# A change to a kernel

A Trainium2 kernel in Tile. Each change is traced through the code before it is run; then its result is given, and at the end why.

## The inputs

From the reference program:

~~~python
D_MODEL = 2048
BATCH = 1
SEQ = 256
DEPTH = 2
N_MIXERS = 2
ATT_GROUPS = ((128, 1), (512, 4), (2048, 16))
N_GROUPS = len(ATT_GROUPS)
HEAD_DIM = 128
HEADS_PER_GROUP = D_MODEL // HEAD_DIM
ATT_WIDTH = HEADS_PER_GROUP * HEAD_DIM
A_IN_COLS = 3 * N_GROUPS * ATT_WIDTH + ATT_WIDTH
BLOCK = 128
N_BUCKETS = 32
MAX_DISTANCE = 2048
CONV_WIDTH = 31
CONV_CH = D_MODEL
B_IN_COLS = 3 * CONV_CH
EPS = 1e-6
N_A = (DEPTH + 1) // 2
N_B = DEPTH // 2
kernel_name = "hybrid_dilated_attn_conformer_conv"
_drawn_inputs = setup_inputs
def setup_inputs(seed: int = 0) -> dict:
    key = jax.random.key(seed)
    ks = jax.random.split(key, 16)
    f32 = jnp.float32
    nrm = lambda k, shape, scale: jax.random.normal(k, shape, f32) * scale
    return {
        "x": nrm(ks[0], (BATCH, SEQ, D_MODEL), 1.0),
        "norm_g": 1.0 + nrm(ks[1], (DEPTH, D_MODEL), 0.02),
        "rel_bias": nrm(ks[2], (N_BUCKETS, N_GROUPS * HEADS_PER_GROUP), 0.3),
        "a_w_in": nrm(ks[3], (N_A, D_MODEL, A_IN_COLS), D_MODEL ** -0.5),
        "a_q_gain": 1.0 + nrm(ks[4], (N_A, N_GROUPS, HEAD_DIM), 0.02),
        "a_k_gain": 1.0 + nrm(ks[5], (N_A, N_GROUPS, HEAD_DIM), 0.02),
        "a_w_out": nrm(ks[6], (N_A, ATT_WIDTH, D_MODEL), ATT_WIDTH ** -0.5),
        "b_w_in": nrm(ks[7], (N_B, D_MODEL, B_IN_COLS), D_MODEL ** -0.5),
        "b_b_in": nrm(ks[8], (N_B, B_IN_COLS), 0.02),
        "b_conv_w": nrm(ks[9], (N_B, CONV_WIDTH, CONV_CH), CONV_WIDTH ** -0.5),
        "b_conv_b": nrm(ks[10], (N_B, CONV_CH), 0.02),
        "b_ln_g": 1.0 + nrm(ks[11], (N_B, CONV_CH), 0.02),
        "b_ln_b": nrm(ks[12], (N_B, CONV_CH), 0.02),
        "b_w_out": nrm(ks[13], (N_B, CONV_CH, D_MODEL), CONV_CH ** -0.5),
        "b_b_out": nrm(ks[14], (N_B, D_MODEL), 0.02),
    }
def setup_inputs(seed=0):
    import zlib
    import numpy as np
    out = dict(_drawn_inputs(seed))
    spreads = {}
    factors = {'norm_g': 4.993,
     'a_q_gain': 8.0,
     'a_k_gain': 8.0,
     'b_b_in': 5.621,
     'b_conv_b': 11.226,
     'b_ln_g': 28.649,
     'b_ln_b': 28.76,
     'b_b_out': 23.864}
    for name, (base, spread) in spreads.items():
        noise = np.random.default_rng([zlib.crc32(name.encode()), seed]).standard_normal(out[name].shape)
        drawn = base * np.exp(spread * noise) if base else spread * noise
        out[name] = __import__('jax').numpy.asarray(drawn.astype(out[name].dtype))
    for name, factor in factors.items():
        out[name] = (out[name] * factor).astype(out[name].dtype)
    return out
~~~

## The kernel

This version passes the check below.

~~~python
import math
from contextlib import ExitStack
import numpy as np
import concourse.bass as bass
import concourse.tile as tile
from concourse import mybir
from concourse.masks import make_identity
from concourse._compat import with_exitstack
F32 = mybir.dt.float32
F32R = mybir.dt.float32r
AF = mybir.ActivationFunctionType
ALU = mybir.AluOpType
AX = mybir.AxisListType
P = 128
D = 2048
S = 256
KT = D // P
NH = 16
NG = 3
DILATION = (1, 4, 16)
WINDOW = (128, 512, 2048)
NSET = 8
CG = 5
TAPS = 31
EPS = 1e-6
NEG = -1.0e30
N_BUCKETS = 32
MAX_DISTANCE = 2048
V_G0, V_G1, V_QG, V_KG, V_BIN = 0, 16, 32, 35, 38
V_CB, V_LG, V_LB, V_BO, V_CW = 86, 102, 118, 134, 150
V_N = V_CW + KT * TAPS
V_HEAD = V_BIN
@with_exitstack
def hybrid_kernel(ctx: ExitStack, tc: tile.TileContext, x_perm, x_nat, vecs, rel, onehot, maskrow,
                  w_in, w_out, v_in, v_out, out):
    nc = tc.nc
    cpool = ctx.enter_context(tc.tile_pool(name="cpool", bufs=1))
    wpool = ctx.enter_context(tc.tile_pool(name="wpool", bufs=5))
    bpool = ctx.enter_context(tc.tile_pool(name="bpool", bufs=1))
    dram = ctx.enter_context(tc.tile_pool(name="dram", bufs=1, space=bass.MemoryType.DRAM))
    psum = ctx.enter_context(tc.tile_pool(name="psum", bufs=1, space=bass.MemoryType.PSUM))
    ctx.enter_context(tc.manual_schedule())
    def bank(tag, name, bufs):
        return psum.tile([P, 512], F32, tag=tag, name=name, bufs=bufs)
    def acc_tile(name):
        return bank("acc", name, 4)
    def t_tile(name):
        return bank("t", name, 2)
    N_A = NSET * CG * 8
    N_WO = N_A + 2 * KT
    N_VI = N_WO + 6 * KT
    N_ALL = N_VI + 2 * KT
    LEAD = 3
    steps = {}
    def at(n, fn, *args):
        steps.setdefault(n, []).append((fn, args))
    units, z_next = [], 0
    for j in range(KT):
        units += [2 * j, 2 * j + 1]
        if j % 2 and z_next < 8:
            units.append(32 + z_next)
            z_next += 1
    units += [32 + j for j in range(z_next, KT)]
    def source(n):
        if n < N_A:
            return w_in[n]
        if n < N_WO:
            return w_out[n - N_A]
        if n < N_VI:
            return v_in[2 * units[(n - N_WO) // 2] + (n - N_WO) % 2]
        return v_out[n - N_VI]
    def low_engine(n):
        if n < N_WO + 6:
            return nc.vector
        if n < N_VI - 3:
            return nc.gpsimd
        return (nc.gpsimd, nc.vector)[n % 2]
    staged = {}
    def stage(n, parts=1):
        raw = wpool.tile([P, 1024], F32, tag="raw", name=f"raw{n}")
        hi = wpool.tile([P, 1024], F32R, tag="hi", name=f"hi{n}")
        lo = wpool.tile([P, 1024], F32R, tag="lo", name=f"lo{n}")
        for p in range(parts):
            sl = slice(p * 1024 // parts, (p + 1) * 1024 // parts)
            nc.sync.dma_start(raw[:, sl], source(n)[:, sl])
            nc.scalar.copy(hi[:, sl], raw[:, sl])
            low_engine(n).tensor_tensor(lo[:, sl], raw[:, sl], hi[:, sl].bitcast(F32), op=ALU.subtract)
        staged[n] = hi, lo
    vec = cpool.tile([P, V_N], F32, name="vec")
    ident = cpool.tile([P, P], F32, name="ident")
    ones = cpool.tile([P, 1], F32, name="ones")
    nhalf = cpool.tile([P, 4], F32, name="nhalf")
    nc.gpsimd.memset(ones, 1.0)
    nc.gpsimd.memset(nhalf, -0.5)
    def rsqrt_mean(dst, src, count, n):
        nc.gpsimd.tensor_scalar(dst, src, 1.0 / count, EPS, op0=ALU.mult, op1=ALU.add)
        nc.gpsimd.tensor_tensor(dst, dst, nhalf[:, :n], op=ALU.pow)
    xh = bpool.tile([P, KT, S], F32R, tag="xh", name="xh")
    xl = bpool.tile([P, KT, S], F32R, tag="xl", name="xl")
    yh = bpool.tile([P, NH, S], F32R, tag="yh", name="yh")
    yl = bpool.tile([P, NH, S], F32R, tag="yl", name="yl")
    ph1 = ExitStack()
    apool = ph1.enter_context(tc.tile_pool(name="apool", bufs=1))
    r0 = cpool.tile([P, 2], F32, name="r0")
    nr0 = cpool.tile([P, 2], F32, name="nr0")
    gqk = cpool.tile([P, NG], F32, name="gqk")
    ssx = apool.tile([P, S], F32, name="ssx")
    def load_x(c):
        xr = apool.tile([P, 2, S], F32, tag=("sc", "pr")[c % 2], name=f"xr{c}", bufs=2)
        nc.sync.dma_start(xr, x_perm[:, c * 2:(c + 1) * 2, :])
        if c == 0:
            nc.sync.dma_start(vec[:, :V_HEAD], vecs[:, :V_HEAD])
        for i in range(2):
            k = c * 2 + i
            g0 = vec[:, V_G0 + k:V_G0 + k + 1]
            nc.scalar.activation(xh[:, k, :], xr[:, i, :], AF.Copy, scale=g0)
            nc.vector.scalar_tensor_tensor(xl[:, k, :], xr[:, i, :], g0, xh[:, k, :].bitcast(F32),
                                           op0=ALU.mult, op1=ALU.subtract)
        sq = apool.tile([P, 2, S], F32, tag="sq", name=f"xsq{c}", bufs=2)
        nc.gpsimd.tensor_tensor(sq, xr, xr, op=ALU.mult)
        if c == 0:
            nc.gpsimd.tensor_tensor(ssx, sq[:, 0], sq[:, 1], op=ALU.add)
        else:
            nc.gpsimd.tensor_tensor(sq[:, 0], sq[:, 0], sq[:, 1], op=ALU.add)
            nc.gpsimd.tensor_tensor(ssx, ssx, sq[:, 0], op=ALU.add)
    def token_sums(ps, c0, src):
        for b in range(2):
            nc.tensor.matmul(ps[:, c0 + b:c0 + b + 1], lhsT=src[:, b * P:(b + 1) * P], rhs=ones, start=True, stop=True)
    def first_norm():
        ps = t_tile("ps_r0")
        token_sums(ps, 0, ssx)
        st = cpool.tile([P, 2], F32, name="st_r0")
        nc.vector.tensor_copy(st, ps[:, :2])
        rsqrt_mean(r0, st, D, 2)
        nc.gpsimd.tensor_scalar(nr0, r0, -1.0, 0.0, op0=ALU.mult, op1=ALU.add)
        nc.vector.scalar_tensor_tensor(gqk, vec[:, V_QG:V_QG + NG], P ** -0.5, vec[:, V_KG:V_KG + NG],
                                       op0=ALU.mult, op1=ALU.mult)
        nc.sync.dma_start(vec[:, V_HEAD:], vecs[:, V_HEAD:])
    btab = dram.tile([NH, 4096], F32, name="btab")
    brow = {}
    def bias_load(f):
        if f == 0:
            brow["rb"] = apool.tile([N_BUCKETS, NG * NH], F32, name="rb")
            nc.sync.dma_start(brow["rb"], rel)
            brow["oh"] = apool.tile([N_BUCKETS, 1024], F32, tag="bt", name="oh", bufs=2)
            brow["row"] = apool.tile([NH, 1024], F32, tag="bt", name="row", bufs=2)
        nc.sync.dma_start(brow["oh"], onehot[:, f * 1024:(f + 1) * 1024])
        nc.sync.dma_start(brow["row"], bass.AP(tensor=maskrow.tensor, offset=maskrow.offset + f * 1024,
                                               ap=[[0, NH], [1, 1024]]))
    def bias_rows(f, half):
        ps = t_tile(f"ps_b{f}_{half}")
        for g, c0, c1 in (((0, 0, 512),), ((1, 0, 256), (2, 256, 512)))[half]:
            nc.tensor.matmul(ps[:NH, c0:c1], lhsT=brow["rb"][:, g * NH:(g + 1) * NH],
                             rhs=brow["oh"][:, half * 512 + c0:half * 512 + c1], start=True, stop=True)
        row = brow["row"][:, half * 512:(half + 1) * 512]
        nc.vector.tensor_tensor(row, ps[:NH, :], row, op=ALU.add)
    def bias_store(f):
        nc.sync.dma_start(btab[:, f * 1024:(f + 1) * 1024], brow["row"])
    for f in range(4):
        at(8 + 6 * f, bias_load, f)
        at(10 + 6 * f, bias_rows, f, 0)
        at(11 + 6 * f, bias_rows, f, 1)
        at(12 + 6 * f, bias_store, f)
    biases = {}
    def load_bias(head):
        bt = apool.tile([P, 2, 512], F32, tag="bt", name=f"bt{head}", bufs=2)
        base = btab[:, :]
        for f in range(4):
            src = bass.AP(tensor=base.tensor, offset=base.offset + head * 4096 + f * 1024,
                          ap=[[1, 64], [128, 8], [1, 64]])
            p0 = (f % 2) * 64
            nc.sync.dma_start(bt[p0:p0 + 64, f // 2, :].rearrange("p (s i) -> p s i", s=8), src)
        biases[head] = bt
    acc_a = {}
    def project(n):
        hi, lo = staged.pop(n)
        cg, kc = divmod(n, 8)
        if kc == 0:
            acc_a[cg] = [acc_tile(f"acc{cg}_{b}") for b in range(2)]
        acc = acc_a[cg]
        for i in range(2):
            k = kc * 2 + i
            wh, wl = hi[:, i * 512:(i + 1) * 512], lo[:, i * 512:(i + 1) * 512]
            for b in range(2):
                sl = slice(b * P, (b + 1) * P)
                nc.tensor.matmul(acc[b], lhsT=xh[:, k, sl], rhs=wh, start=k == 0, stop=False)
                nc.tensor.matmul(acc[b], lhsT=xl[:, k, sl], rhs=wh, start=False, stop=False)
                nc.tensor.matmul(acc[b], lhsT=xh[:, k, sl], rhs=wl, start=False, stop=k == KT - 1)
    class Set:
        pass
    sets = [Set() for _ in range(NSET)]
    for hs in range(NSET):
        sets[hs].qk, sets[hs].qn, sets[hs].rq, sets[hs].pq, sets[hs].pp = {}, {}, {}, {}, {}
        sets[hs].hs = hs
    def qk_sums(hs, g):
        acc = acc_a[hs * CG + g]
        for b in range(2):
            n = f"{hs}_{g}_{b}"
            sq = apool.tile([P, 4, P], F32, tag="sq", name=f"sq{n}", bufs=2)
            nc.scalar.activation(sq, acc[b].rearrange("p (c d) -> p c d", c=4), AF.Square, scale=r0[:, b:b + 1])
            ss = apool.tile([P, 4], F32, tag="ss", name=f"ss{n}", bufs=2)
            nc.vector.tensor_reduce(ss, sq, op=ALU.add, axis=AX.X)
            rq = apool.tile([P, 4], F32, tag="rq", name=f"rq{n}", bufs=2)
            rsqrt_mean(rq, ss, P, 4)
            nc.gpsimd.tensor_scalar(rq, rq, r0[:, b:b + 1], 0.0, op0=ALU.mult, op1=ALU.add)
            sets[hs].rq[g, b] = rq
    def qk_norm(hs, g):
        acc = acc_a.pop(hs * CG + g)
        for b in range(2):
            qn = apool.tile([P, 4, P], F32, tag="qn", name=f"qn{hs}_{g}_{b}", bufs=2)
            nc.vector.tensor_tensor(qn, acc[b].rearrange("p (c d) -> p c d", c=4),
                                    sets[hs].rq[g, b][:, :, None].to_broadcast([P, 4, P]), op=ALU.mult)
            sets[hs].qn[g, b] = qn
    def qk_turn(hs, g, b):
        ps = t_tile(f"psq{hs}_{g}_{b}").rearrange("p (c d) -> p c d", c=4)
        qn = sets[hs].qn.pop((g, b))
        for c in range(4):
            nc.tensor.transpose(ps[:, c, :], qn[:, c, :], ident)
        sets[hs].pq[g, b] = ps
    def qk_split(hs, g, b):
        if b == 0:
            qh = apool.tile([P, 4, S], F32R, tag="qh", name=f"qh{hs}_{g}", bufs=3)
            ql = apool.tile([P, 4, S], F32R, tag="ql", name=f"ql{hs}_{g}", bufs=3)
            sets[hs].qk[g] = qh, ql
        qh, ql = sets[hs].qk[g]
        ps = sets[hs].pq.pop((g, b))
        sl = slice(b * P, (b + 1) * P)
        nc.scalar.copy(qh[:, 0:2, sl], ps[:, 0:2])
        nc.scalar.activation(qh[:, 2:4, sl], ps[:, 2:4], AF.Copy, scale=gqk[:, g:g + 1])
        nc.vector.tensor_tensor(ql[:, 0:2, sl], ps[:, 0:2], qh[:, 0:2, sl].bitcast(F32), op=ALU.subtract)
        nc.vector.scalar_tensor_tensor(ql[:, 2:4, sl], ps[:, 2:4], gqk[:, g:g + 1],
                                       qh[:, 2:4, sl].bitcast(F32), op0=ALU.mult, op1=ALU.subtract)
    def v_split(hs, part, width):
        acc = acc_a[hs * CG + 3 + part]
        out_ = []
        for b in range(2):
            vh = apool.tile([P, width], F32R, tag=f"vh{part}", name=f"vh{hs}_{part}_{b}", bufs=2)
            vl = apool.tile([P, width], F32R, tag=f"vl{part}", name=f"vl{hs}_{part}_{b}", bufs=2)
            nc.scalar.activation(vh, acc[b][:, :width], AF.Copy, scale=r0[:, b:b + 1])
            nc.vector.scalar_tensor_tensor(vl, acc[b][:, :width], r0[:, b:b + 1], vh.bitcast(F32),
                                           op0=ALU.mult, op1=ALU.subtract)
            out_.append((vh, vl))
        if part == 0:
            sets[hs].v01 = out_
        else:
            sets[hs].v2 = out_
    def z_take(hs):
        acc = acc_a.pop(hs * CG + 4)
        sets[hs].zs = []
        for b in range(2):
            zs = apool.tile([P, S], F32, tag="zs", name=f"zs{hs}_{b}", bufs=2)
            nc.scalar.activation(zs, acc[b][:, 256:512], AF.Copy, scale=r0[:, b:b + 1])
            sets[hs].zs.append(zs)
    def z_gate(hs):
        for b in range(2):
            zs = sets[hs].zs[b]
            e = apool.tile([P, S], F32, tag="e", name=f"e{hs}_{b}", bufs=2)
            nc.scalar.activation(e, zs, AF.Exp, scale=-1.0)
            nc.vector.tensor_scalar(e, e, 1.0, None, op0=ALU.add)
            nc.vector.reciprocal(e, e)
            nc.vector.tensor_tensor(zs, zs, e, op=ALU.mult)
    class Unit:
        pass
    def scores(u):
        u.sl = slice(u.b * P, (u.b + 1) * P)
        u.ps = bank("s", f"s{u.n}", 1)
        for g, (c0, c1, ks) in enumerate(((0, 256, slice(0, S)), (256, 384, u.sl), (384, 512, u.sl))):
            qh, ql = u.set.qk[g]
            h = u.h
            nc.tensor.matmul(u.ps[:, c0:c1], lhsT=qh[:, h, u.sl], rhs=qh[:, 2 + h, ks], start=True, stop=False)
            nc.tensor.matmul(u.ps[:, c0:c1], lhsT=qh[:, h, u.sl], rhs=ql[:, 2 + h, ks], start=False, stop=False)
            nc.tensor.matmul(u.ps[:, c0:c1], lhsT=ql[:, h, u.sl], rhs=qh[:, 2 + h, ks], start=False, stop=True)
    def softmax(u):
        sc = apool.tile([P, 512], F32, tag="sc", name=f"sc{u.n}", bufs=2)
        u.m = apool.tile([P, 4], F32, tag="m", name=f"m{u.n}", bufs=4)
        nc.vector.tensor_tensor(sc.rearrange("p (s i) -> p s i", s=8), u.ps.rearrange("p (s i) -> p s i", s=8),
                                biases[u.head][:, u.b, :].rearrange("p (s i) -> p s i", s=8)[:, :, ::-1], op=ALU.add)
        nc.vector.tensor_reduce(u.m[:, 1:2], sc, op=ALU.max, axis=AX.X, negate=True)
        u.pr = apool.tile([P, 4, P], F32, tag="pr", name=f"pr{u.n}", bufs=2)
        nc.scalar.activation(u.pr.rearrange("p a b -> p (a b)"), sc, AF.Exp, bias=u.m[:, 1:2], accum_out=u.m[:, 2:3])
    def weigh(u):
        nc.vector.reciprocal(u.m[:, 3:4], u.m[:, 2:3])
        pr = u.pr.rearrange("p a b -> p (a b)")
        nc.gpsimd.tensor_scalar(pr, pr, u.m[:, 3:4], 0.0, op0=ALU.mult, op1=ALU.add)
    def turn(u):
        u.pt = t_tile(f"pt{u.n}").rearrange("p (c q) -> p c q", c=4)
        for c in range(4):
            nc.tensor.transpose(u.pt[:, c, :], u.pr[:, c, :], ident)
    def split(u):
        if u.b == 0:
            u.set.pp[u.h] = apool.tile([P, 4, 4, P], F32R, tag="pp", name=f"pp{u.n}", bufs=1)
        pp = u.set.pp[u.h]
        hi, lo = pp[:, :, 1 + u.b, :], pp[:, :, 3 * u.b, :]
        nc.scalar.copy(hi, u.pt)
        nc.vector.tensor_tensor(lo, u.pt, hi.bitcast(F32), op=ALU.subtract)
    def values(st, h):
        pp, v01, v2 = st.pp.pop(h), st.v01, st.v2
        st.po = bank("o", f"o{st.hs}_{h}", 1)
        po = st.po
        cs = slice(h * P, (h + 1) * P)
        for i in range(2):
            vh, vl = v01[i]
            for n, (w, m) in enumerate(((vh, pp[:, i, 1:3, :]), (vh, pp[:, i, 0:4:3, :]), (vl, pp[:, i, 1:3, :]))):
                nc.tensor.matmul(po[:, P:3 * P], lhsT=w[:, cs], rhs=m, start=i == 0 and n == 0, stop=False,
                                 skip_group_check=True)
        for b in range(2):
            q0 = (1 + b) * P
            for i, ((vh, vl), col) in enumerate(((v01[b], 2 + h), (v2[b], h))):
                cs = slice(col * P, (col + 1) * P)
                nc.tensor.matmul(po[:, 2 * b * P:2 * (b + 1) * P], lhsT=vh[:, cs], rhs=pp[:, 2 + i, 2 * b:2 * b + 2, :],
                                 start=False, stop=False, skip_group_check=True)
                nc.tensor.matmul(po[:, q0:q0 + P], lhsT=vl[:, cs], rhs=pp[:, 2 + i, 1 + b, :],
                                 start=False, stop=i == 1, skip_group_check=True)
    def gated(st, h):
        po = st.po.rearrange("p (c q) -> p c q", c=4)
        xs = apool.tile([P, 2, P], F32, tag="xs", name=f"xs{st.hs}_{h}", bufs=1)
        st.y = apool.tile([P, 2, P], F32, tag="y", name=f"y{st.hs}_{h}", bufs=2)
        nc.scalar.copy(xs, po[:, 0:4:3, :])
        nc.vector.tensor_tensor(st.y, po[:, 1:3, :], xs, op=ALU.add)
        nc.vector.tensor_tensor(st.y, st.y, st.gz[:, h, :, :], op=ALU.mult)
    def y_split(st, h):
        head = 2 * st.hs + h
        src = st.y.rearrange("p b (f i) -> p (b f) i", f=2)
        hi = yh[:, head, :].rearrange("p (i f) -> p f i", f=4)
        lo = yl[:, head, :].rearrange("p (i f) -> p f i", f=4)
        nc.scalar.copy(hi, src)
        nc.vector.tensor_tensor(lo, src, hi.bitcast(F32), op=ALU.subtract)
    def z_turn(hs):
        sets[hs].pz = t_tile(f"pz{hs}").rearrange("p (h b q) -> p h b q", h=2, b=2)
        for h in range(2):
            for b in range(2):
                nc.tensor.transpose(sets[hs].pz[:, h, b, :], sets[hs].zs[b][:, h * P:(h + 1) * P], ident)
    def z_put(hs):
        sets[hs].gz = apool.tile([P, 2, 2, P], F32, tag="gz", name=f"gz{hs}", bufs=1)
        nc.scalar.copy(sets[hs].gz, sets[hs].pz)
    for hs in range(NSET):
        n0 = hs * CG * 8
        last = hs == NSET - 1
        for h in range(2):
            at(n0 + 34 + 2 * h, load_bias, 2 * hs + h)
        for g in range(NG):
            e = n0 + g * 8 + 7
            if e == 7:
                at(e + 1, first_norm)
                at(e + 2, qk_sums, hs, g)
            else:
                at(e + 1, qk_sums, hs, g)
            at(e + 3, qk_norm, hs, g)
            e += hs > 0 and g == 0
            at(e + 4, qk_turn, hs, g, 0)
            at(e + 5, qk_split, hs, g, 0)
            at(e + 5, qk_turn, hs, g, 1)
            at(e + 6, qk_split, hs, g, 1)
        at(n0 + 32, v_split, hs, 0, 512)
        e = n0 + 39
        at(e + 1 - last, v_split, hs, 1, 256)
        at(e + 1 - last, z_take, hs)
        at(e + 2, z_gate, hs)
        for i in range(4):
            u = Unit()
            u.set, u.h, u.b, u.head, u.n = sets[hs], i // 2, i % 2, 2 * hs + i // 2, f"{hs}_{i}"
            t = e + 1 + 2 * i if last else e + 3 + 3 * i
            for dt, fn in ((0, scores), (1, softmax), (2, weigh), (3, turn), (4, split)):
                at(t + dt, fn, u)
            if u.b == 1:
                at(t + 5, values, sets[hs], u.h)
                at(t + 6, gated, sets[hs], u.h)
                at(t + 7, y_split, sets[hs], u.h)
        at(e + 4 + 2 * last, z_turn, hs)
        at(e + 5 + 2 * last, z_put, hs)
    oacc = {}
    def project_out(n, n0, mh, ml, tag):
        hi, lo = staged.pop(n)
        m = n - n0
        if m < KT:
            if m == 0:
                oacc["w"] = [acc_tile(f"{tag}w{i}") for i in range(4)]
            for ct in range(8):
                acc = oacc["w"][ct // 2][:, (ct % 2) * S:(ct % 2 + 1) * S]
                wh, wl = hi[:, ct * P:(ct + 1) * P], lo[:, ct * P:(ct + 1) * P]
                nc.tensor.matmul(acc, lhsT=wh, rhs=mh[:, m, :], start=m == 0 and ct % 2 == 0, stop=False,
                                 skip_group_check=True)
                nc.tensor.matmul(acc, lhsT=wh, rhs=ml[:, m, :], start=False, stop=False, skip_group_check=True)
                nc.tensor.matmul(acc, lhsT=wl, rhs=mh[:, m, :], start=False, stop=m == KT - 1, skip_group_check=True)
                oacc[ct] = acc
        else:
            ct, half = 8 + (m - KT) // 2, m % 2
            if half == 0:
                oacc[ct] = acc_tile(f"{tag}{ct}")[:, :S]
            products(oacc[ct], hi, lo, half, mh, ml)
    def products(acc, hi, lo, half, mh, ml):
        for i in range(8):
            k = half * 8 + i
            wh, wl = hi[:, i * P:(i + 1) * P], lo[:, i * P:(i + 1) * P]
            nc.tensor.matmul(acc, lhsT=wh, rhs=mh[:, k, :], start=k == 0, stop=False)
            nc.tensor.matmul(acc, lhsT=wh, rhs=ml[:, k, :], start=False, stop=False)
            nc.tensor.matmul(acc, lhsT=wl, rhs=mh[:, k, :], start=False, stop=k == KT - 1)
    f = Set()
    def load_residual():
        f.x1 = bpool.tile([P, KT, S], F32, tag="xh", name="x1")
        for q in range(4):
            nc.sync.dma_start(f.x1[:, q * 4:(q + 1) * 4, :], x_nat[:, q * 4:(q + 1) * 4, :])
    def open_second():
        ph1.close()
        f.pool = ctx.enter_context(tc.tile_pool(name="fpool", bufs=1))
        f.hh = f.pool.tile([P, KT, S], F32R, name="hh")
        f.hl = f.pool.tile([P, KT, S], F32R, name="hl")
        f.gate = f.pool.tile([P, KT, S], F32, name="gate")
        f.d = bpool.tile([P, KT, S], F32, tag="xl", name="d")
        f.ss1 = f.pool.tile([P, S], F32, name="ss1")
        f.r1 = f.pool.tile([P, S], F32, name="r1")
        f.mu = f.pool.tile([P, S], F32, name="mu")
        f.usum = f.pool.tile([P, S], F32, name="usum")
        f.dsum = f.pool.tile([P, S], F32, name="dsum")
        f.qsum = f.pool.tile([P, S], F32, name="qsum")
    def residual(ct):
        nc.vector.tensor_tensor(f.x1[:, ct, :], oacc.pop(ct), f.x1[:, ct, :], op=ALU.add)
    def square_sum(ct):
        if ct == 0:
            nc.scalar.activation(f.ss1, f.x1[:, ct, :], AF.Square)
            return
        sq = f.pool.tile([P, S], F32, tag="sq1", name=f"sq1_{ct}", bufs=2)
        nc.scalar.activation(sq, f.x1[:, ct, :], AF.Square)
        (nc.vector if ct == KT - 1 else nc.gpsimd).tensor_tensor(f.ss1, f.ss1, sq, op=ALU.add)
    def h_split(ct):
        g1 = vec[:, V_G1 + ct:V_G1 + ct + 1]
        nc.scalar.activation(f.hh[:, ct, :], f.x1[:, ct, :], AF.Copy, scale=g1)
        nc.vector.scalar_tensor_tensor(f.hl[:, ct, :], f.x1[:, ct, :], g1, f.hh[:, ct, :].bitcast(F32),
                                       op0=ALU.mult, op1=ALU.subtract)
    at(N_A, load_residual)
    at(N_A + 14, open_second)
    for ct in range(KT):
        if ct < 8:
            at(N_A + KT - 1, residual, ct)
            at(N_A + KT + ct // 2, h_split, ct)
            at(N_A + KT + ct // 2, square_sum, ct)
        else:
            e = N_A + KT + 2 * (ct - 8) + 1
            at(e, residual, ct)
            at(e, h_split, ct)
            at(e, square_sum, ct)
    def spread(ps, c0, col):
        for b in range(2):
            nc.tensor.matmul(ps[:, c0 + b * P:c0 + (b + 1) * P], lhsT=col[:, b:b + 1].to_broadcast([P, P]), rhs=ident,
                             start=True, stop=True)
    def r1_sums():
        f.ps = acc_tile("ps_r1")
        token_sums(f.ps, 0, f.ss1)
        st = f.pool.tile([P, 2], F32, name="st_r1")
        nc.vector.tensor_copy(st, f.ps[:, :2])
        f.rc = f.pool.tile([P, 2], F32, name="rc_r1")
        rsqrt_mean(f.rc, st, D, 2)
    def r1_spread():
        spread(f.ps, S, f.rc)
        nc.scalar.copy(f.r1, f.ps[:, S:2 * S])
    at(N_WO, r1_sums)
    at(N_WO + 1, r1_spread)
    bacc_ = {}
    def project_b(n):
        hi, lo = staged.pop(n)
        i, half = divmod(n - N_WO, 2)
        if half == 0:
            bacc_[units[i]] = acc_tile(f"b{units[i]}")[:, :S]
        products(bacc_[units[i]], hi, lo, half, f.hh, f.hl)
    line = []
    HALF_J = 6
    clock = [0.0]
    def busy(us):
        clock[0] += us
    def run_line(now):
        clock[0] = max(clock[0], now)
        while line and clock[0] < now + 2.64:
            cost, fn, args = line.pop(0)[1:]
            fn(*args)
            busy(cost)
    def glu_gate(j):
        f.tg = f.pool.tile([P, S], F32, tag="tg", name=f"tg{j}", bufs=2)
        nc.vector.tensor_tensor(f.tg, bacc_.pop(2 * j + 1), f.r1, op=ALU.mult)
        bg = V_BIN + 16 + j
        nc.scalar.activation(f.tg, f.tg, AF.Sigmoid, bias=vec[:, bg:bg + 1])
        busy(0.34)
    def glu_value(j):
        f.ta = f.pool.tile([P, S], F32, tag="ta", name=f"ta{j}", bufs=2)
        nc.vector.tensor_tensor(f.ta, bacc_.pop(2 * j), f.r1, op=ALU.mult)
        busy(0.34)
    def glu(j):
        u = f.pool.tile([P, TAPS - 1 + S], F32, tag="u", name=f"u{j}", bufs=3)
        nc.gpsimd.memset(u[:, :TAPS - 1], 0.0)
        nc.vector.scalar_tensor_tensor(u[:, TAPS - 1:], f.ta, vec[:, V_BIN + j:V_BIN + j + 1], f.tg,
                                       op0=ALU.add, op1=ALU.mult)
        busy(0.4)
        at(f.n + 1, conv_line, j, u)
    def conv_line(j, u):
        c = []
        cw = V_CW + j * TAPS
        before = [i for i, x in enumerate(line) if x[0] == ("merge", j - 2)]
        first = (("first", j), 0.0, conv_first, (j, u, cw, c))
        if before:
            line.insert(before[0] + 1, first)
        else:
            conv_first(j, u, cw, c)
        for t in range(2, TAPS):
            line.append((("tap", j), 0.4, conv_tap, (u, cw, c, t)))
        line.append((("merge", j), 0.7, conv_merge, (j, c)))
    def conv_first(j, u, cw, c):
        tags = (("s", "o"), ("t", "t"))[j % 2]
        c += [bank(tags[i], f"c{j}_{i}", 2 if tags[i] == "t" else 1)[:, :S] for i in range(2)]
        nc.scalar.activation(c[0], u[:, 0:S], AF.Identity, scale=vec[:, cw:cw + 1], bias=vec[:, V_CB + j:V_CB + j + 1])
        nc.scalar.activation(c[1], u[:, 1:1 + S], AF.Copy, scale=vec[:, cw + 1:cw + 2])
    def conv_tap(u, cw, c, t):
        nc.vector.scalar_tensor_tensor(c[t % 2], u[:, t:t + S], vec[:, cw + t:cw + t + 1], c[t % 2],
                                       op0=ALU.mult, op1=ALU.add)
    def conv_merge(j, c):
        half = f.pool.tile([P, S], F32, tag="half", name=f"half{j}", bufs=2)
        if j <= HALF_J:
            nc.scalar.copy(half, c[1])
        else:
            nc.vector.tensor_tensor(half, c[1], f.mu, op=ALU.subtract)
        nc.vector.tensor_tensor(f.d[:, j, :], c[0], half, op=ALU.add)
        if j == 0:
            nc.gpsimd.tensor_copy(f.usum, f.d[:, 0, :])
        elif j < HALF_J:
            nc.gpsimd.tensor_tensor(f.usum, f.usum, f.d[:, j, :], op=ALU.add)
            if j == HALF_J - 1:
                at(f.n + 2, mid_sums)
                at(f.n + 4, mid_spread)
        elif j == HALF_J:
            nc.vector.tensor_tensor(f.d[:, :j + 1, :], f.d[:, :j + 1, :], f.mu[:, None, :].to_broadcast([P, j + 1, S]),
                                    op=ALU.subtract)
            busy(2.2)
            at(f.n + 1, gather, 0)
            at(f.n + 2, gather, j)
            for i in range(1, j):
                at(f.n + 2 + 4 * i, gather, i)
        else:
            gather(j)
            if j == KT - 1:
                at(f.n + 2, ln_sums)
    def mid_sums():
        f.ps = acc_tile("ps_mid")
        token_sums(f.ps, 0, f.usum)
        f.mc = f.pool.tile([P, 2], F32, name="mc")
        nc.vector.tensor_scalar(f.mc, f.ps[:, :2], 1.0 / (HALF_J * P), None, op0=ALU.mult)
    def mid_spread():
        spread(f.ps, S, f.mc)
        nc.scalar.copy(f.mu, f.ps[:, S:2 * S])
    def gather(j):
        d = f.d[:, j, :]
        eng = nc.vector if j == KT - 1 else nc.gpsimd
        if j == 0:
            nc.scalar.activation(f.qsum, d, AF.Square)
            return
        sq = f.pool.tile([P, S], F32, tag="sq1", name=f"lsq{j}", bufs=2)
        nc.scalar.activation(sq, d, AF.Square)
        eng.tensor_tensor(f.qsum, f.qsum, sq, op=ALU.add)
        if j == HALF_J:
            nc.gpsimd.tensor_copy(f.dsum, d)
        elif j > HALF_J:
            eng.tensor_tensor(f.dsum, f.dsum, d, op=ALU.add)
    def ln_sums():
        f.ps = acc_tile("ps_ln")
        token_sums(f.ps, 0, f.dsum)
        token_sums(f.ps, 2, f.qsum)
        st = f.pool.tile([P, 4], F32, name="st_ln")
        nc.vector.tensor_scalar(st, f.ps[:, :4], 1.0 / D, None, op0=ALU.mult)
        vv = f.pool.tile([P, 2], F32, name="vv")
        nc.vector.tensor_tensor(vv, st[:, :2], st[:, :2], op=ALU.mult)
        nc.vector.tensor_tensor(vv, st[:, 2:4], vv, op=ALU.subtract)
        f.rn = f.pool.tile([P, 4], F32, name="rn")
        rsqrt_mean(f.rn[:, :2], vv, 1, 2)
        nc.vector.scalar_tensor_tensor(f.rn[:, 2:4], st[:, :2], -1.0, f.rn[:, :2], op0=ALU.mult, op1=ALU.mult)
        at(f.n + 2, ln_spread)
    def ln_spread():
        ps = t_tile("ps_rn")
        spread(ps, 0, f.rn[:, 0:2])
        spread(ps, S, f.rn[:, 2:4])
        f.rnb = f.pool.tile([P, 2, S], F32, name="rnb")
        nc.scalar.copy(f.rnb.rearrange("p a b -> p (a b)"), ps)
        f.bh = bpool.tile([P, KT, S], F32R, tag="yh", name="bh")
        f.bl = bpool.tile([P, KT, S], F32R, tag="yl", name="bl")
        for q in range(KT // 2):
            t = max(f.n + 1 + q, N_VI + 2 * q - 6)
            at(t + 2, norm_low, q)
            at(t + 1, norm_high, q)
            at(t, norm, q)
    def norm(q):
        js = slice(2 * q, 2 * q + 2)
        uq = f.d[:, js, :]
        for i in range(2):
            nc.vector.tensor_tensor(uq, uq, f.rnb[:, i:i + 1, :].to_broadcast([P, 2, S]), op=(ALU.mult, ALU.add)[i])
        for i in range(2):
            j = 2 * q + i
            nc.scalar.activation(f.d[:, j, :], f.d[:, j, :], AF.Silu, scale=vec[:, V_LG + j:V_LG + j + 1],
                                 bias=vec[:, V_LB + j:V_LB + j + 1])
    def norm_high(q):
        js = slice(2 * q, 2 * q + 2)
        uq = f.d[:, js, :]
        nc.vector.tensor_tensor(uq, uq, f.gate[:, js, :], op=ALU.mult)
        nc.scalar.copy(f.bh[:, js, :], uq)
    def norm_low(q):
        js = slice(2 * q, 2 * q + 2)
        uq = f.d[:, js, :]
        nc.vector.tensor_tensor(f.bl[:, js, :], uq, f.bh[:, js, :].bitcast(F32), op=ALU.subtract)
    def z_scale(j):
        nc.vector.tensor_tensor(f.gate[:, j, :], bacc_.pop(32 + j), f.r1, op=ALU.mult)
        busy(0.34)
    def z_silu(j):
        nc.scalar.activation(f.gate[:, j, :], f.gate[:, j, :], AF.Silu, bias=vec[:, V_BIN + 32 + j:V_BIN + 33 + j])
    def add_bias(j):
        nc.scalar.activation(f.x1[:, j, :], f.x1[:, j, :], AF.Identity, bias=vec[:, V_BO + j:V_BO + j + 1])
    glu_end = 0
    for i, un in enumerate(units):
        e = N_WO + 2 * i + 1
        if un >= 32:
            at(e + (i < len(units) - 1), z_scale, un - 32)
        elif un % 2 == 0:
            at(e + 1, glu_value, un // 2)
        else:
            late = 0 if un == 1 else 1
            at(e + late, glu_gate, un // 2)
            at(e + late + 1, glu, un // 2)
            glu_end = e + late + 1
    for i, un in enumerate(units):
        e = N_WO + 2 * i + 1
        if un >= 32:
            j = un - 32
            at(max(e + 2, glu_end + 2 + j // 2), z_silu, j)
    for j in range(KT):
        at(N_WO + 12 + 3 * j, add_bias, j)
    def store(ct):
        o = f.pool.tile([P, S], F32, tag="ob", name=f"ob{ct}", bufs=8)
        nc.vector.tensor_tensor(o, oacc.pop(ct), f.x1[:, ct, :], op=ALU.add)
        if ct == KT - 1:
            nc.sync.dma_start(out[ct], o)
        else:
            at(f.n + 1, nc.sync.dma_start, out[ct], o)
    for ct in range(KT):
        if ct < 8:
            at(N_VI + KT - 1, store, ct)
        else:
            at(N_VI + KT + 2 * (ct - 8) + 1, store, ct)
    load_x(0)
    stage(0, 2)
    make_identity(nc, ident)
    for n in range(1, LEAD):
        load_x(n)
        stage(n)
    for n in range(N_ALL):
        f.n = n
        if n + LEAD < N_ALL:
            if n + LEAD < 8:
                load_x(n + LEAD)
            stage(n + LEAD)
        if n < N_A:
            project(n)
        elif n < N_WO:
            project_out(n, N_A, yh, yl, "wo")
        elif n < N_VI:
            project_b(n)
        else:
            project_out(n, N_VI, f.bh, f.bl, "vo")
        for fn, args in steps.pop(n, ()):
            fn(*args)
        if N_WO <= n:
            run_line(2.64 * (n - N_WO))
def _bucket(dist):
    half = N_BUCKETS // 2
    d = np.maximum(dist, 1).astype(np.float32)
    ratio = np.log(d / np.float32(half)).astype(np.float32) / np.float32(math.log(MAX_DISTANCE / half))
    large = half + (ratio * np.float32(N_BUCKETS - half)).astype(np.int32)
    return np.where(dist < half, dist, np.minimum(large, N_BUCKETS - 1))
def _bias_constants():
    onehot = np.zeros((N_BUCKETS, 4, 8, 128), np.float32)
    mask = np.full((4, 8, 128), NEG, np.float32)
    for f in range(4):
        for s in range(8):
            g = 0 if s < 4 else 1 if s < 6 else 2
            fk = s if s < 4 else 2 * (f // 2) + s % 2
            dil, win = DILATION[g], WINDOW[g]
            for j in range(127):
                dist = 4 * (j - 63) + f - fk
                if dist >= 0 and dist % dil == 0 and dist <= win:
                    mask[f, s, j] = 0.0
                    onehot[int(_bucket(np.array(dist))), f, s, j] = 1.0
    return onehot.reshape(N_BUCKETS, 4096), mask.reshape(1, 4096)
def _tiles(w):
    c = w.shape[1] // P
    return w.reshape(2, 8, P, c, P).transpose(3, 0, 2, 1, 4).reshape(c, 2, P, 1024)
def _out_chunks(w):
    rows = w[:, :1024].reshape(KT, P, 1024)
    return np.concatenate([rows, _tiles(w[:, 1024:]).reshape(KT, P, 1024)])
def kernel(**inputs):
    import concourse.bacc as _bacc
    import concourse.tile as _tile
    from concourse.bass_utils import run_bass_kernel_spmd as _run
    a = {k: np.asarray(v) for k, v in inputs.items()}
    x = a["x"][0]
    arrays = {}
    arrays["x_perm"] = x.reshape(64, 4, KT, P).transpose(3, 2, 1, 0).reshape(P, KT, S)
    arrays["x_nat"] = x.reshape(S, KT, P).transpose(2, 1, 0)
    def cols(v):
        return v.reshape(-1, P).T
    arrays["vecs"] = np.concatenate([
        cols(a["norm_g"][0]), cols(a["norm_g"][1]), a["a_q_gain"][0].T, a["a_k_gain"][0].T,
        cols(a["b_b_in"][0]), cols(a["b_conv_b"][0]), cols(a["b_ln_g"][0]), cols(a["b_ln_b"][0]),
        cols(a["b_b_out"][0]),
        a["b_conv_w"][0].reshape(TAPS, KT, P).transpose(2, 1, 0).reshape(P, KT * TAPS)], axis=1)
    arrays["rel"] = a["rel_bias"]
    arrays["onehot"], arrays["maskrow"] = _bias_constants()
    w = a["a_w_in"][0].reshape(D, 10, NSET, 2 * P)
    order = [0, 1, 3, 4, 6, 7, 2, 5, 8, 9]
    w = np.stack([w[:, o] for o in order], axis=2)
    w = w.reshape(8, 2, P, NSET, CG, 512).transpose(3, 4, 0, 2, 1, 5)
    arrays["w_in"] = w.reshape(NSET * CG * 8, P, 1024)
    arrays["w_out"] = _out_chunks(a["a_w_out"][0])
    vi = a["b_w_in"][0].reshape(D, 3, KT, P)
    ag = vi[:, :2].transpose(0, 2, 1, 3).reshape(D, 2 * D)
    arrays["v_in"] = _tiles(np.concatenate([ag, vi[:, 2].reshape(D, D)], axis=1)).reshape(96, P, 1024)
    arrays["v_out"] = _out_chunks(a["b_w_out"][0])
    arrays = {k: np.ascontiguousarray(v) for k, v in arrays.items()}
    nc = _bacc.Bacc("TRN2", target_bir_lowering=False, num_devices=1)
    args = [nc.dram_tensor(k, v.shape, mybir.dt.from_np(v.dtype), kind="ExternalInput").ap() for k, v in arrays.items()]
    args.append(nc.dram_tensor("out_t", (KT, P, S), F32, kind="ExternalOutput").ap())
    with _tile.TileContext(nc) as tc:
        hybrid_kernel(tc, *args)
    r = _run(nc, [arrays], core_ids=[0])
    got = np.asarray(r.results[0]["out_t"])
    return np.ascontiguousarray(got.reshape(D, S).T)[None]
~~~

## The check

Each version is built for the chip and then run in the instruction-level simulator with its race detector on. The run must end, and the outputs must be finite and agree with the reference within bounds. A version can fail by a data race, a semaphore race, a deadlock, NaN or inf, wrong values, a read of memory that it has not written, or a refusal by the build. The simulator fills memory that was never written with NaN and refuses most reads of bytes that still belong to an earlier tile. Tile gives a tile its slot at its first write; tiles of one tag take their slots in the order in which the code first writes them, while other ready work may be reordered; a deadlock over slots is found when the kernel is built. The race detector takes semaphore waits and drains, with what follows from them, as order. Queue order serves between TensorE's matmuls and transposes, except in the row-tile case below; on another engine it does not order a compute instruction's write after an earlier compute instruction's read, whatever the distance. It also counts as data races, when nothing orders them, two engines on one PSUM bank and 32-partition quadrant, reads included; two matmuls from different row tiles of one tiling mode into one bank and quadrant; and two Pool instructions in which different Q7 cores both read or both write the same 16 partitions, the cores being counted from each operand's start partition. A wait on an engine's compute instruction covers its earlier compute instructions. Most reads of SBUF or PSUM bytes last written under another tensor's name are refused, padding included.

## Change 1, to the kernel above

~~~diff
--- before.py
+++ after.py
@@ -74,7 +74,7 @@
             return nc.vector
         if n < N_VI - 3:
             return nc.gpsimd
-        return (nc.gpsimd, nc.vector)[n % 2]
+        return nc.vector if n % 3 == 0 else nc.gpsimd
     staged = {}
     def stage(n, parts=1):
         raw = wpool.tile([P, 1024], F32, tag="raw", name=f"raw{n}")
@@ -399,7 +399,7 @@
     def load_residual():
         f.x1 = bpool.tile([P, KT, S], F32, tag="xh", name="x1")
         for q in range(4):
-            nc.sync.dma_start(f.x1[:, q * 4:(q + 1) * 4, :], x_nat[:, q * 4:(q + 1) * 4, :])
+            at(N_A + 1 + 2 * q, nc.sync.dma_start, f.x1[:, q * 4:(q + 1) * 4, :], x_nat[:, q * 4:(q + 1) * 4, :])
     def open_second():
         ph1.close()
         f.pool = ctx.enter_context(tc.tile_pool(name="fpool", bufs=1))
@@ -571,6 +571,7 @@
         nc.vector.scalar_tensor_tensor(f.rn[:, 2:4], st[:, :2], -1.0, f.rn[:, :2], op0=ALU.mult, op1=ALU.mult)
         at(f.n + 2, ln_spread)
     def ln_spread():
+        print("ln_spread", f.n, N_VI)
         ps = t_tile("ps_rn")
         spread(ps, 0, f.rn[:, 0:2])
         spread(ps, S, f.rn[:, 2:4])
@@ -579,28 +580,27 @@
         f.bh = bpool.tile([P, KT, S], F32R, tag="yh", name="bh")
         f.bl = bpool.tile([P, KT, S], F32R, tag="yl", name="bl")
         for q in range(KT // 2):
-            t = max(f.n + 1 + q, N_VI + 2 * q - 6)
-            at(t + 2, norm_low, q)
-            at(t + 1, norm_high, q)
-            at(t, norm, q)
+            t = max(f.n + 1 + q, N_VI + 2 * q - 8)
+            for dt, fn in enumerate((norm, norm_silu, norm_gate, norm_high, norm_low)):
+                at(t + dt, fn, q)
     def norm(q):
         js = slice(2 * q, 2 * q + 2)
         uq = f.d[:, js, :]
         for i in range(2):
             nc.vector.tensor_tensor(uq, uq, f.rnb[:, i:i + 1, :].to_broadcast([P, 2, S]), op=(ALU.mult, ALU.add)[i])
-        for i in range(2):
-            j = 2 * q + i
+    def norm_silu(q):
+        for j in (2 * q, 2 * q + 1):
             nc.scalar.activation(f.d[:, j, :], f.d[:, j, :], AF.Silu, scale=vec[:, V_LG + j:V_LG + j + 1],
                                  bias=vec[:, V_LB + j:V_LB + j + 1])
+    def norm_gate(q):
+        js = slice(2 * q, 2 * q + 2)
+        nc.vector.tensor_tensor(f.d[:, js, :], f.d[:, js, :], f.gate[:, js, :], op=ALU.mult)
     def norm_high(q):
         js = slice(2 * q, 2 * q + 2)
-        uq = f.d[:, js, :]
-        nc.vector.tensor_tensor(uq, uq, f.gate[:, js, :], op=ALU.mult)
-        nc.scalar.copy(f.bh[:, js, :], uq)
+        nc.scalar.copy(f.bh[:, js, :], f.d[:, js, :])
     def norm_low(q):
         js = slice(2 * q, 2 * q + 2)
-        uq = f.d[:, js, :]
-        nc.vector.tensor_tensor(f.bl[:, js, :], uq, f.bh[:, js, :].bitcast(F32), op=ALU.subtract)
+        nc.vector.tensor_tensor(f.bl[:, js, :], f.d[:, js, :], f.bh[:, js, :].bitcast(F32), op=ALU.subtract)
     def z_scale(j):
         nc.vector.tensor_tensor(f.gate[:, j, :], bacc_.pop(32 + j), f.r1, op=ALU.mult)
         busy(0.34)
~~~

### Trace

1. The diff, in order.
 - `low_engine`: for n ≥ N_VI-3 the `lo` subtraction goes to vector when n % 3 == 0, else gpsimd. It touches tags `raw`, `hi`, `lo`.
 - `load_residual`: the four DMAs into `f.x1` (tag `xh`) move to steps N_A+1, +3, +5, +7.
 - `ln_spread`: a print is added.
 - Its scheduling: t becomes `max(f.n + 1 + q, N_VI + 2 * q - 8)`, and five stages run at t to t+4 where three ran at t to t+2.
 - `norm` loses its Silu to `norm_silu`, the gate product moves to `norm_gate`, and `norm_high` and `norm_low` read `f.d[:, js, :]` directly. These touch `f.d`, `f.gate`, `f.bh` (tag `yh`) and `f.bl` (tag `yl`).

2. `low_engine`. Both engines already take this subtraction elsewhere, and the operands `raw`, `hi`, `lo` are all SBUF, which GpSimd may access. For n = N_VI-3 onward the choice only shifts load between the two queues. Each `lo` is still written in `stage(n)` before `staged.pop(n)`. This closes.

3. `load_residual`. Does any read of `f.x1` come before its DMA? The first readers are `at(N_A + KT - 1, residual, ct)` at N_A+15, and the last DMA is at N_A+7. The `at` calls are made while step N_A runs and name later steps, so none is lost. The slot of tag `xh` is taken at the first write, at N_A+1, and the last `xh` reader is `project(N_A-1)`. It closes on those step numbers, with the tile framework generating the waits.

4. The stage split. `project_out` is called before `steps.pop(n)` in each trip. At n = N_VI+m it reads `mh[:, m, :]` and `ml[:, m, :]`, that is `f.bh` and `f.bl`. So `norm_low(q)` must sit at a step no later than N_VI+2q-1. With the second arm of the max, t+4 = N_VI+2q-4, which is early enough. With the first arm, t+4 = f.n+5+q, and for q = 0 this needs f.n ≤ N_VI-6. The old form put `norm_low(0)` at f.n+3 and needed f.n ≤ N_VI-4. The question is which step runs `ln_spread`.

5. `ln_spread` runs two steps after `ln_sums`, which runs two steps after the merge of j = 15. Let m = n-N_WO, so N_VI is m = 96. `run_line` pops entries while clock < 2.64(m+1). One convolution costs 29 × 0.4 + 0.7 = 12.3. `busy` adds 0.34 + 0.34 + 0.4 per j, and 0.34 per `z_scale`. Unit 2j+1 has index 2j+1+j//2, so `conv_line` arrives at m = 5, 10, 16, 20, 26, 30, 36, and so on to 76 (j = 14) and 80 (j = 15).

6. The clock by hand. j = 0 starts at 13.2 and ends at 26.58 with its busies. j = 1 ends at 39.90. The line is then empty until m = 16, so j = 2 starts at 42.24 and ends at 55.62. After it: j = 3 at 69.0, j = 4 at 82.72, j = 5 at 96.1. j = 6 carries the extra 2.2 of `HALF_J` and ends at about 112.0. From there a backlog stays: j = 7 at 125.7, j = 8 at 139.5, j = 9 at 152.8, j = 10 at 166.6, j = 11 at 179.9, j = 12 at 193.7, j = 13 at 207.4, j = 14 at 220.8, j = 15 at 234.1.

7. The last merge costs 0.7, so it is popped at a clock of about 233.4. Step m = 87 stops at 232.32 and m = 88 runs up to 234.96, so the merge falls in m = 88. `ln_sums` is then at 90 and `ln_spread` at 92, which is N_VI-4. This equals the latest value the old schedule allowed, which agrees with the old code being sound. For the new form to hold, the merge would have to come by m = 86, whose limit is 229.68. That is 3.7 below the computed clock, more than any rounding in this count.

8. The new steps with f.n = 92. For q = 0, t = max(93, 88) = 93: norm at 93, silu 94, gate 95, `norm_high` 96, `norm_low` 97. At m = 96 `project_out` runs first and issues matmuls on `f.bh[:, 0, :]` and `f.bl[:, 0, :]`, and only afterwards does `norm_high(0)` write `bh`. At 97 it reads `bl[:, 1, :]`, again before `norm_low(0)`. For q = 1, t = 94 and `norm_low` is at 98, after the read of `bl[:, 2, :]` in trip 98. For q = 2, t = 95 and low is at 99 against a read at 100, which is fine. For q = 7, t = max(100, 102) = 102 and low is at 106 against a read at 110, also fine.

9. What does the early read meet? `f.bh` and `f.bl` are new tiles on tags `yh` and `yl`, and nothing has written them under those names. The dependency tracker follows program order, so it has no earlier write to wait for. The slots last held the attention output. The read is therefore of unwritten bytes or of another tile's bytes, on every schedule.

10. `norm_gate` against `z_silu`. `glu_end` is m = 79 and `z_silu(0)` and `z_silu(1)` are at 81, before the gate at 95. `z_silu(15)` is at 97, and `norm_gate(7)` is at 104. The move of the gate product closes. The successive stages of one q have separate steps in the right order, and their in-place writes of `f.d` are tracked.

11. Weighing. The residual DMAs, the engine choice and the gate order hold. The certain fault is the first use of `f.bh` and `f.bl` at step N_VI, ahead of `norm_high(0)` and `norm_low(0)`. The forecast is a refused read of memory not yet written under those tiles' names.

Verdict before the run: it reads memory that it has not written, or goes out of bounds (chance of passing: 4 in 100).

### Result

The version read memory that it had not written, or went out of bounds.

~~~text
RuntimeError: Attempt to read data for sbuf tensor bh_13364 (id: 1998) accessed memory that's potentially conflicting with
  - yh_79 (line 100, id: 12)
~~~

## Trying a fix

Steps 8 and 9 found it: `bh_13364` is read while its `yh`-tag bytes still belong to `yh_79`. A repair must place `norm_high(q)` and `norm_low(q)` by step N_VI+2q-1, keeping five stages. Clamping at the `at` call does so without moving `ln_spread`.

~~~diff
--- before.py
+++ after.py
@@ -583,5 +583,5 @@
             t = max(f.n + 1 + q, N_VI + 2 * q - 8)
             for dt, fn in enumerate((norm, norm_silu, norm_gate, norm_high, norm_low)):
-                at(t + dt, fn, q)
+                at(min(t + dt, N_VI + 2 * q - 1), fn, q)
     def norm(q):
         js = slice(2 * q, 2 * q + 2)
~~~

With `f.n` at 92, q = 0 runs at 93, 94, 95, 95, 95 and q = 1 at 94, 95, 96, 97, 97. Both precede trips 96 and 98; later pairs already meet the bound. Clamped stages share a step but keep their append order, and every step stays after 92. No tile or slot is added. The remaining risk is another fault hidden in the moved residual DMAs, which the code does not suggest. Chance of passing: 92 in 100.

The patched version passed the check.

The run confirms that clamping the stages lets the changed version pass, and it was not run on a chip. It cures the fault: the writes now precede the reads in program order, so Tile makes the matmuls wait for them. It gives up the separate steps of `norm_gate`, `norm_high` and `norm_low` for q = 0, and of the last two for q = 1. The clamp holds while `f.n` is at most N_VI-2. The residual DMAs and `low_engine` were not tested alone.

## Why change 1 failed

The deciding rule is in the driver loop: `project_out(n, N_VI, f.bh, f.bl, "vo")` precedes `steps.pop(n, ())`, so `norm_high(q)` and `norm_low(q)` must be queued for a step no later than N_VI+2q-1. The old three-stage form put `norm_low(0)` at 95, which protected the passing kernel. The change put `norm_high(0)` at 96 and `norm_low(0)` at 97, counted from N_WO, both after the matmuls of step 96.

No write precedes the read in program order, so no wait protects it. A chip would multiply whatever the buffer held, likely attention output: real harm (not run).

The trace in hindsight. The forecast was right, and by the right cause. Step 8 decided it, resting on the clock of steps 5 to 7. One figure of step 6 is false: j = 5 ends at 96.44, not 96.1, because the 0.34 of `glu_value(7)` in step N_WO+36 comes before its merge; the later totals include that 0.34, so nothing else moves. The message settles the choice in step 9 between unwritten bytes and another tile's bytes: it names `yh`. It does not itself test steps 2, 3 and 10, but the patched version keeps those edits and passes. No step rested on left-out lines.

To carry over. When a staged producer gains stages, place its last stage by the step at which its scheduler actually runs, simulating any cost clock, and compare it with the first consumer step, noting whether the consumer is issued before or after that step's queued work.
